# Filler matmuls on the tensor engine around the start-up phase and the second norm

A Trainium2 kernel in raw Bass, reviewed for correctness before it was run.

## The reference

~~~python
import math
import jax, jax.numpy as jnp
from jax import lax
import numpy as np
D_MODEL = 2048
BATCH = 1
SEQ = 256
DEPTH = 1
N_Q_HEADS = 16
N_KV_HEADS = 4
HEAD_DIM = 64
WINDOW = 128
ATTN_BLOCK = 128
N_BUCKETS = 32
MAX_DISTANCE = 128
GLA_HEADS = 4
GLA_DK = D_MODEL // 2 // GLA_HEADS
GLA_DV = D_MODEL // GLA_HEADS
GLA_LOWRANK = 16
GLA_NORMALIZER = 16.0
GLA_CHUNK = 64
D_FF = 5632
CONV_WIDTH = 3
EPS = 1e-6
NEG_INF = -1e30
ATTN_Q_W = N_Q_HEADS * HEAD_DIM
ATTN_KV_W = N_KV_HEADS * HEAD_DIM
GLA_K_W = GLA_HEADS * GLA_DK
GLA_V_W = GLA_HEADS * GLA_DV
IN_SPLITS = (ATTN_Q_W, ATTN_KV_W, ATTN_KV_W, GLA_K_W, GLA_K_W, GLA_V_W, GLA_V_W, GLA_LOWRANK, D_MODEL, D_MODEL)
D_IN = sum(IN_SPLITS)
kernel_name = "hybrid_swa_sink_gla_convffn_adaln"
def rms_norm(x, gain):
    xf = x.astype(jnp.float32)
    y = xf * lax.rsqrt(jnp.mean(xf * xf, axis=-1, keepdims=True) + EPS)
    return (y * gain.astype(jnp.float32)).astype(x.dtype)
def modulate(h, shift, scale):
    return h * (1 + scale[:, None, :]) + shift[:, None, :]
def t5_bucket(dist):
    max_exact = N_BUCKETS // 2
    d = jnp.maximum(dist, 0)
    large = max_exact + (jnp.log(jnp.maximum(d, 1).astype(jnp.float32) / max_exact)
                         / math.log(MAX_DISTANCE / max_exact) * (N_BUCKETS - max_exact)).astype(jnp.int32)
    large = jnp.minimum(large, N_BUCKETS - 1)
    return jnp.where(d < max_exact, d, large)
def sliding_window_attention(q, k, v, q_gain, k_gain, sinks, rel_bias_table):
    B, S = q.shape[0], q.shape[1]
    nb = S // ATTN_BLOCK
    G = N_Q_HEADS // N_KV_HEADS
    f32 = jnp.float32
    q = rms_norm(q, q_gain)
    k = rms_norm(k, k_gain)
    qb = q.reshape(B, nb, ATTN_BLOCK, N_KV_HEADS, G, HEAD_DIM)
    def band(t):
        tb = t.reshape(B, nb, ATTN_BLOCK, N_KV_HEADS, HEAD_DIM)
        prev = jnp.pad(tb, ((0, 0), (1, 0), (0, 0), (0, 0), (0, 0)))[:, :-1]
        return jnp.concatenate([prev, tb], axis=2)
    kb, vb = band(k), band(v)
    scores = jnp.einsum('bnqhgd,bnkhd->bhgnqk', qb, kb, preferred_element_type=f32) * (HEAD_DIM ** -0.5)
    i = jnp.arange(ATTN_BLOCK)[:, None]
    j = jnp.arange(2 * ATTN_BLOCK)[None, :]
    dist = i + ATTN_BLOCK - j
    in_window = (dist >= 0) & (dist < WINDOW)
    first_block = (jnp.arange(nb) == 0)[:, None, None]
    valid = in_window[None] & ~(first_block & (j < ATTN_BLOCK)[None])
    bias = rel_bias_table[t5_bucket(dist)].astype(f32)
    bias = bias.transpose(2, 0, 1).reshape(N_KV_HEADS, G, 1, ATTN_BLOCK, 2 * ATTN_BLOCK)
    scores = jnp.where(valid, scores + bias, NEG_INF)
    sink = sinks.astype(f32).reshape(N_KV_HEADS, G, 1, 1, 1)
    m = jnp.maximum(jnp.max(scores, axis=-1, keepdims=True), sink)
    p = jnp.exp(scores - m)
    probs = p / (jnp.sum(p, axis=-1, keepdims=True) + jnp.exp(sink - m))
    out = jnp.einsum('bhgnqk,bnkhd->bnqhgd', probs.astype(vb.dtype), vb)
    return out.reshape(B, S, ATTN_Q_W).astype(q.dtype)
def gated_linear_attention(q, k, v, gk_log, out_gate, o_gain):
    B, S = q.shape[0], q.shape[1]
    nc = S // GLA_CHUNK
    C = GLA_CHUNK
    f32 = jnp.float32
    def chunk(t):
        return t.astype(f32).reshape(B, nc, C, GLA_HEADS, t.shape[-1]).transpose(0, 3, 1, 2, 4)
    qc = chunk(q) * (GLA_DK ** -0.5)
    kc = chunk(k)
    vc = chunk(v)
    g = jnp.cumsum(chunk(gk_log), axis=3)
    g_last = g[:, :, :, -1:, :]
    q_dec = qc * jnp.exp(g)
    k_inv = kc * jnp.exp(-g)
    k_to_end = kc * jnp.exp(g_last - g)
    causal = jnp.tril(jnp.ones((C, C), dtype=bool))
    A = jnp.where(causal, jnp.einsum('bhnid,bhnjd->bhnij', q_dec, k_inv), 0.0)
    o_intra = jnp.einsum('bhnij,bhnjv->bhniv', A, vc)
    def step(state, inp):
        qd, kte, vv, decay = inp
        o = jnp.einsum('bhcd,bhdv->bhcv', qd, state)
        state = decay[..., None] * state + jnp.einsum('bhcd,bhcv->bhdv', kte, vv)
        return state, o
    xs = (jnp.moveaxis(q_dec, 2, 0), jnp.moveaxis(k_to_end, 2, 0), jnp.moveaxis(vc, 2, 0),
          jnp.moveaxis(jnp.exp(g_last[:, :, :, 0, :]), 2, 0))
    state0 = jnp.zeros((B, GLA_HEADS, GLA_DK, GLA_DV), f32)
    _, o_inter = lax.scan(step, state0, xs)
    o = o_intra + jnp.moveaxis(o_inter, 0, 2)
    o = o.transpose(0, 2, 3, 1, 4).reshape(B, S, GLA_HEADS, GLA_DV)
    o = rms_norm(o, o_gain) * jax.nn.silu(out_gate.astype(f32))
    return o.reshape(B, S, GLA_V_W).astype(q.dtype)
def conv_ffn(h, w_up, conv_w, conv_b, w_down):
    S = h.shape[1]
    u = h @ w_up
    up = jnp.pad(u, ((0, 0), (CONV_WIDTH - 1, 0), (0, 0)))
    y = conv_b
    for tap in range(CONV_WIDTH):
        y = y + conv_w[tap] * up[:, tap:tap + S]
    a, b = jnp.split(y, 2, axis=-1)
    return (jax.nn.silu(a) * b) @ w_down
def setup_inputs(seed: int = 0) -> dict:
    key = jax.random.key(seed)
    ks = jax.random.split(key, 24)
    f32 = jnp.float32
    L, D = DEPTH, D_MODEL
    def nrm(k, shape, scale):
        return jax.random.normal(k, shape, f32) * scale
    return {
        "x": nrm(ks[0], (BATCH, SEQ, D), 1.0),
        "c": nrm(ks[1], (BATCH, D), 1.0),
        "rel_bias_table": nrm(ks[2], (N_BUCKETS, N_Q_HEADS), 0.5),
        "w_ada": nrm(ks[3], (L, D, 6 * D), D ** -0.5),
        "b_ada": nrm(ks[4], (L, 6 * D), 0.02),
        "norm1_gain": 1.0 + nrm(ks[5], (L, D), 0.02),
        "w_in": nrm(ks[6], (L, D, D_IN), D ** -0.5),
        "q_norm_gain": 1.0 + nrm(ks[7], (L, HEAD_DIM), 0.02),
        "k_norm_gain": 1.0 + nrm(ks[8], (L, HEAD_DIM), 0.02),
        "attn_sinks": nrm(ks[9], (L, N_Q_HEADS), 0.5),
        "w_gk_up": nrm(ks[10], (L, GLA_LOWRANK, GLA_K_W), GLA_LOWRANK ** -0.5),
        "b_gk": nrm(ks[11], (L, GLA_K_W), 0.02),
        "gla_norm_gain": 1.0 + nrm(ks[12], (L, GLA_DV), 0.02),
        "w_branch_attn": nrm(ks[13], (L, ATTN_Q_W, D), ATTN_Q_W ** -0.5),
        "w_branch_gla": nrm(ks[14], (L, GLA_V_W, D), GLA_V_W ** -0.5),
        "w_out": nrm(ks[15], (L, D, D), D ** -0.5),
        "norm2_gain": 1.0 + nrm(ks[16], (L, D), 0.02),
        "w_ffn_up": nrm(ks[17], (L, D, 2 * D_FF), D ** -0.5),
        "ffn_conv_w": nrm(ks[18], (L, CONV_WIDTH, 2 * D_FF), CONV_WIDTH ** -0.5),
        "ffn_conv_b": nrm(ks[19], (L, 2 * D_FF), 0.02),
        "w_ffn_down": nrm(ks[20], (L, D_FF, D), D_FF ** -0.5),
    }
def reference(x, c, rel_bias_table, w_ada, b_ada, norm1_gain, w_in, q_norm_gain, k_norm_gain,
              attn_sinks, w_gk_up, b_gk, gla_norm_gain, w_branch_attn, w_branch_gla, w_out,
              norm2_gain, w_ffn_up, ffn_conv_w, ffn_conv_b, w_ffn_down):
    B, S = x.shape[0], x.shape[1]
    offsets = []
    acc = 0
    for width in IN_SPLITS[:-1]:
        acc += width
        offsets.append(acc)
    c_act = jax.nn.silu(c)
    for l in range(DEPTH):
        mod = c_act @ w_ada[l] + b_ada[l]
        shift1, scale1, gate1, shift2, scale2, gate2 = jnp.split(mod, 6, axis=-1)
        h = modulate(rms_norm(x, norm1_gain[l]), shift1, scale1)
        proj = h @ w_in[l]
        aq, ak, av, gq, gk, gv, gr, glr, ga, gb = jnp.split(proj, offsets, axis=-1)
        y_attn = sliding_window_attention(
            aq.reshape(B, S, N_Q_HEADS, HEAD_DIM),
            ak.reshape(B, S, N_KV_HEADS, HEAD_DIM),
            av.reshape(B, S, N_KV_HEADS, HEAD_DIM),
            q_norm_gain[l], k_norm_gain[l], attn_sinks[l], rel_bias_table)
        gk_log = jax.nn.log_sigmoid((glr @ w_gk_up[l] + b_gk[l]).astype(jnp.float32)) / GLA_NORMALIZER
        y_gla = gated_linear_attention(
            gq.reshape(B, S, GLA_HEADS, GLA_DK),
            gk.reshape(B, S, GLA_HEADS, GLA_DK),
            gv.reshape(B, S, GLA_HEADS, GLA_DV),
            gk_log.reshape(B, S, GLA_HEADS, GLA_DK),
            gr.reshape(B, S, GLA_HEADS, GLA_DV),
            gla_norm_gain[l])
        merged = (jax.nn.sigmoid(ga) * (y_attn @ w_branch_attn[l])
                  + jax.nn.sigmoid(gb) * (y_gla @ w_branch_gla[l]))
        x = x + gate1[:, None, :] * (merged @ w_out[l])
        h2 = modulate(rms_norm(x, norm2_gain[l]), shift2, scale2)
        x = x + gate2[:, None, :] * conv_ffn(h2, w_ffn_up[l], ffn_conv_w[l], ffn_conv_b[l], w_ffn_down[l])
    return x
_drawn_inputs = setup_inputs
def setup_inputs(seed=0):
    import zlib
    import numpy as np
    out = dict(_drawn_inputs(seed))
    spreads = {}
    factors = {'norm1_gain': 5.208,
     'q_norm_gain': 8.0,
     'k_norm_gain': 8.0,
     'attn_sinks': 200.0,
     'b_gk': 8.0,
     'gla_norm_gain': 8.0,
     'norm2_gain': 14.109,
     'ffn_conv_b': 16.573,
     'rel_bias_table': 5.2}
    for name, (base, spread) in spreads.items():
        noise = np.random.default_rng([zlib.crc32(name.encode()), seed]).standard_normal(out[name].shape)
        drawn = base * np.exp(spread * noise) if base else spread * noise
        out[name] = __import__('jax').numpy.asarray(drawn.astype(out[name].dtype))
    for name, factor in factors.items():
        out[name] = (out[name] * factor).astype(out[name].dtype)
    return out
~~~

## The kernel before

This version passed the check below.

Parts that the change does not touch are left out, as marked.

~~~python
from contextlib import ExitStack
import numpy as np
import concourse.bass as bass
from concourse import mybir
F32 = mybir.dt.float32
F32R = mybir.dt.float32r
ALU = mybir.AluOpType
ACT = mybir.ActivationFunctionType
AX = mybir.AxisListType
ds = bass.ds
P = 128
D = 2048
T = 256
KT = D // P
NB = 512
NT = NB // P
HQ, HKV, DH = 16, 4, 64
NBUCKETS, MAXDIST = 32, 128
GH, DK, DV, LR, CH = 4, 256, 512, 16, 64
FF = 5632
FT = FF // P
D_IN = 11792
EPS = 1e-6
MASKED = -1e30
C_AQ, C_AKV, C_GQ, C_GV, C_GR, C_GLR = 0, 1024, 1536, 3584, 5632, 7680
C_GA, C_GB = 7696, 9744
SLOTS = 4
AHEAD = 4
ADA_SLOTS = 4
ADA_W = 1024
ADA_COLS = ADA_W // P
U_GA3 = 24
U_QKV = 32
U_GQK = 56
U_GV = 88
U_GR = 120
U_MERGE = 152
MERGE_UNITS = 8 + 4 + 8
U_WOUT = U_MERGE + 4 * MERGE_UNITS
U_UP = U_WOUT + 32
UP_STEPS = FF // NB
U_DOWN = U_UP + 16 * UP_STEPS
DOWN_UNITS = FT // 2
UNITS = U_DOWN + 4 * DOWN_UNITS
QK_STEPS = ((55, 56, 52), (56, 58, 54), (58, 60, 56))
EARLY = 8
PE_PARTS = ((1, 3), (5, 7), (5, 7), (5, 7), (5, 7), (7,), (7,), (7,))
DVE_PARTS = tuple(tuple(p for p in range(EARLY) if p not in mine) for mine in PE_PARTS)
COLS_BEFORE = tuple(2 * sum(len(p) for p in DVE_PARTS[:q]) for q in range(9))
E_GATE1, E_GATE2 = 4, 8
MOD_TILE = (None, None, 48, 56, 32, 40, 64, 72, 80, 88)
WOUT_EXTRA = ((1, 2, 1, 2), (1, 1, 1, 2), (1, 1, 1, 2), ())
# ... lines 53 to 93 left out
def layer(nc, x, c, rel, w_ada, b_ada, g1, w_in, qg, kg, sinks, wgk, bgk, ggla, wba, wbg, wo, g2,
          w_up, conv_w, conv_b, w_dn, onehot, out):
    rel_dram = nc.dram_tensor("bias_by_distance", (HQ, P + 1, P), F32, kind="Internal").ap()
    ga_dram = nc.dram_tensor("ga_before_shift", (4, P, 2, NB), F32, kind="Internal").ap()
# ... lines 98 to 107 left out
    KB = 1024
# ... lines 109 to 190 left out
    ident = sb("ident", 204, [P, P])
    ones = sb("ones", 204.5, [P, P])
    vec = sb("vec", 205, [P, 5, P])
    def small(name, row, col, shape):
# ... lines 195 to 204 left out
    snkrow = sb("snkrow", 131.25, [1, HQ])
    halves = sb("halves", 130.5, [P, P])
    keep = sb("keep", 133, [P, T])
    at = sb("at", 115, [P, 384])
    psum = nc.alloc_psum_tensor("ps", [P, 8, NB], F32)
    ps = psum[:, 0:4].rearrange("p (b c) (j t) -> p b (c j) t", b=2, t=T)
    b4 = psum[:, 4]
    b56 = psum[:, 5:7].rearrange("p c (j t) -> p (c j) t", t=T)
    b7 = psum[:, 7]
    ps_tok = psum[:, 0:4].rearrange("p (b a) n -> p b a n", b=2)
    b56_tok = psum[:, 5:7]
    modp = b4[:, 0:ADA_COLS]
    rs_b = psum[:, 0, 0:T]
    hi_b4 = b4[:, T:2 * T]
    V_BADA = vec[:, 0, 0:96]
    V_G1 = vec[:, 0, 96:112]
    V_C = vec[:, 0, 112:128]
    V_G2 = vec[:, 1, 88:104]
    V_BGK = vec[:, 1, 104:112]
    V_GG = vec[:, 1, 112:116]
    V_QG = vec[:, 1, 116:117]
    V_KG = vec[:, 1, 117:118]
    with ExitStack() as ctx:
        def sem(name):
            return ctx.enter_context(nc.semaphore(name))
# ... lines 230 to 413 left out
        def _(pool):
            own = Own(pool, pool_own)
            own(pool.memset(ident[:], 1.0))
            own(pool.affine_select(out=ident[:], in_=ident[:], compare_op=ALU.is_equal, fill=0.0, base=0,
                                   pattern=[[-1, P]], channel_multiplier=1))
            own(pool.memset(ones[:], 1.0))
            own(pool.memset(halves[:], 0.0))
            own(pool.memset(halves[0:DH, 0:DH], 1.0))
            own(pool.memset(halves[DH:P, DH:P], 1.0))
            pool.memset(eps[:], EPS).then_inc(consts, 1)
            pool.wait_ge(consts, 1)
# ... lines 425 to 458 left out
        def _(act):
# ... lines 460 to 761 left out
            with act.Fori(0, UP_STEPS) as i:
                for b, cv in enumerate((cva, cvb)):
                    u = Run(U_UP + 8 * b, i, 16)
                    act.wait_ge(used, u.at(8))
                    act.activation(up[:], psum[:, 4 * (1 - b):4 * (2 - b), T:2 * T], ACT.Copy).then_inc(lo_half, 1)
                    for k in range(8):
                        hi(u, 8 + AHEAD + k)
# ... lines 769 to 786 left out
        def _(dve):
            own = Own(dve, dve_own)
            TT, TS, STT = dve.tensor_tensor, dve.tensor_scalar, dve.scalar_tensor_tensor
# ... lines 790 to 1114 left out
                        times_c(a, kt, kt, first=kt == 0)
                        kt += 1
                    if b == 0 and k == AHEAD + 3:
                        merged_lo(3)
                    if b == 3 and k == AHEAD + 5:
                        take_mod(7)
                        dve.wait_ge(mod_ready, 8)
                        own(STT(out=a2[:], in0=mod[:, 4 * KT:5 * KT], scalar=1.0, in1=V_G2, op0=ALU.add, op1=ALU.mult))
                dve.wait_ge(x_back[b], 16)
                dve.wait_ge(mod_ready, 6)
                if b < 3:
                    dve.wait_ge(used, u.at(8))
                    TT(gated[:], ps_tok[:, par], gate1[:, cols].unsqueeze(1).broadcast_to([P, 2, NB]), ALU.mult).then_inc(ps_free[par], 1)
                    dve.wait_ge(ps_free[par], 14 + (b + 1) // 2)
                    TT(x1[:, :, cols], gated[:], x1[:, :, cols], ALU.add).then_inc(x1_done, 1)
                else:
                    dve.wait_ge(wout_half, 1)
                    own(TT(gated[:, 0], ps_tok[:, par, 0], gate1[:, cols], ALU.mult))
                    TT(x1[:, 0, cols], gated[:, 0], x1[:, 0, cols], ALU.add).then_inc(x1_half, 1)
                    dve.wait_ge(used, u.at(8))
                    TT(gated[:, 1], ps_tok[:, par, 1], gate1[:, cols], ALU.mult).then_inc(ps_free[par], 1)
                    dve.wait_ge(ps_free[par], 14 + (b + 1) // 2)
                    TT(x1[:, 1, cols], gated[:, 1], x1[:, 1, cols], ALU.add).then_inc(x1_done, 1)
                dve.wait_ge(x1_done, b + 1)
                if b < 3:
                    lo(u, 7 + AHEAD)
            dve.wait_ge(x1sq_done, 8)
            dve.tensor_reduce(rs2[:], ssq[:], AX.X, ALU.add).then_inc(n2_sum, 1)
            lo(Run(U_WOUT + 24), 7 + AHEAD)
            dve.wait_ge(n2_rstd, 1)
            own(dve.reciprocal(rs2[:], rs2[:]))
            for t in range(2):
                f = TS(diag2[:, t * P:(t + 1) * P], ident[:], rs2[:, t:t + 1], None, ALU.mult)
            f.then_inc(diag2_done, 1)
            def h2_f(pair):
                if pair >= 2:
                    dve.wait_ge(h2_ready, pair - 1)
                dve.wait_ge(x1T_ready, pair // 2 + 1)
                for j in range(2):
                    kt = 2 * pair + j
                    f = STT(out=xr[:, kt % 4], in0=x1T[:, kt], scalar=a2[:, kt:kt + 1], in1=rs_b, op0=ALU.mult, op1=ALU.mult)
                    own.note(f) if j == 0 else f.then_inc(h2f, 1)
            def h2_lo_of(pair):
                dve.wait_ge(h2f, pair + 1)
                dve.wait_ge(h2hi_done, pair + 1)
                for j in range(2):
                    kt = 2 * pair + j
                    f = STT(out=h2[:, kt, 1], in0=xr[:, kt % 4], scalar=mod[:, 3 * KT + kt:3 * KT + kt + 1],
                            in1=h2[:, kt, 0].bitcast(F32), op0=ALU.add, op1=ALU.subtract)
                    own.note(f) if j == 0 else f.then_inc(h2_ready, 1)
            dve.wait_ge(rs_row, 1)
            for pair in range(8):
                h2_f(pair)
                if pair:
                    h2_lo_of(pair - 1)
            h2_lo_of(7)
            for k in range(AHEAD, 8 + AHEAD):
                lo(Run(U_UP), k)
            with dve.Fori(0, UP_STEPS) as i:
                own.enter(i, 2 * 7)
                for b, cv in enumerate((cva, cvb)):
                    par = (1 + b) % 2
                    u = Run(U_UP + 8 * b, i, 16)
                    dve.wait_ge(lo_half, i * 2 + (b + 1))
                    TT(up[:], psum[:, 4 * (1 - b):4 * (2 - b), 0:T], up[:], ALU.add).then_inc(ps_free[par], 1)
                    for k in range(8):
                        lo(u, 8 + AHEAD + k)
                        if k < 2:
                            tiles = (2 * k, 2 * k + 1)
                            dve.wait_ge(cv0, i * 8 + (4 * b + 2 * k + 2))
                            for j in tiles:
                                f = STT(out=cv[:, j, 1:T], in0=up[:, j, 0:T - 1], scalar=vec[:, 3, ds(i * NT + (b * FT + j), 1)],
                                        in1=cv[:, j, 1:T], op0=ALU.mult, op1=ALU.add)
                                own.note(f) if j % 2 == 0 else own(f)
                            for j in tiles:
                                f = STT(out=cv[:, j, 2:T], in0=up[:, j, 0:T - 2], scalar=vec[:, 2, ds(i * NT + (b * FT + j), 1)],
                                        in1=cv[:, j, 2:T], op0=ALU.mult, op1=ALU.add)
                                f.then_inc(cv_done, 1) if j == NT - 1 else own.note(f)
                        if k == 3 and b == 1:
                            dve.wait_ge(cv_done, i * 2 + 2)
                            dve.wait_ge(sil_done, i + 1)
                            TT(cvb[:], cva[:], cvb[:], ALU.mult).then_inc(gf_done, 1)
                        if k == 5 and b == 1:
                            dve.wait_ge(ghi_done, i + 1)
                            TT(g_lo[:, ds(i * NT, NT)], cvb[:], g_hi[:, ds(i * NT, NT)].bitcast(F32), ALU.subtract).then_inc(g_ready, 1)
                own.leave(UP_STEPS)
            def block_out(b):
                cols = slice(b * NB, (b + 1) * NB)
                dve.wait_ge(mod_ready, E_GATE2 + 1 + b // 2)
                for t in range(2):
                    if t == 0:
                        dve.wait_ge(down_half, b + 1)
                    else:
                        dve.wait_ge(used, U_DOWN + (b + 1) * DOWN_UNITS)
                    own(TT(ytmp[:, b % 2, t], psum[:, 2 * ((b + 2) % 4) + t], gate2[:, cols], ALU.mult))
                    TT(outs[:, b, t], ytmp[:, b % 2, t], x1[:, t, cols], ALU.add).then_inc(outs_ready, 1)
            for d in range(8 + AHEAD, 4 * DOWN_UNITS):
                lo(Run(U_DOWN), d)
                n = gate2_tile(d)
                if n is not None:
                    times_c(Run(KT * E_GATE2), n, n % KT, acc_dn, n % KT == 0, ada_dn)
                if d == 28:
                    dve.wait_ge(gate2_in, 16)
                    take_gate(E_GATE2, gate2, 0, (psum[:, 0], psum[:, 1]))
                if d == 33:
                    block_out(0)
                if d == 46:
                    block_out(1)
                if d == 52:
                    take_gate(E_GATE2 + 1, gate2, 1, (psum[:, 2], psum[:, 3]))
                if d == 68:
                    block_out(2)
            block_out(3)
        @block.tensor
        def _(pe):
            def mm(out, lhsT, rhs, start, stop=False):
                return pe.matmul(out, lhsT, rhs, start=start, stop=stop, skip_group_check=True)
            def up_unit(u, k, b):
                pe.wait_ge(lo_done, u.at(k + 1))
                s = u.slot(k)
                for q in range(2):
                    kt = 2 * k + q
                    for j in range(NT):
                        cols = slice(j * P, (j + 1) * P)
                        bank = psum[:, 4 * (1 - b) + j]
                        mm(bank, w_hi[:, s, q, cols], h2[:, kt].rearrange("p a t -> p (a t)"), kt == 0)
                        f = mm(bank[:, T:2 * T], w_lo[:, s, q, cols], h2[:, kt, 0], False, kt == KT - 1)
                f.then_inc(used, 1)
            def token_unit(u, k, out2, xh, xl, last, half_done=None):
                pe.wait_ge(lo_done, u.at(k + 1))
                s = u.slot(k)
                order = [(q, t) for q in range(2) for t in range(2)]
                if half_done is not None:
                    order = [(q, t) for t in range(2) for q in range(2)]
                for q, t in order:
                    kt = 2 * k + q
                    tok = slice(t * P, (t + 1) * P)
                    mm(out2[:, t], xh[:, kt, tok], w_hi[:, s, q], kt == 0)
                    mm(out2[:, t], xl[:, kt, tok], w_hi[:, s, q], False)
                    f = mm(out2[:, t], xh[:, kt, tok], w_lo[:, s, q], False, last and q == 1)
                    if half_done is not None and (q, t) == (1, 0):
                        f.then_inc(half_done, 1)
                f.then_inc(used, 1)
            def unit(u, k, par, xh, xl, last, kind="feature"):
                pe.wait_ge(lo_done, u.at(k + 1))
                s = u.slot(k)
                for q in range(2):
                    kt = 2 * k + q
                    end = last and q == 1
                    if kind in ("feature", "keys+values"):
                        for j in range(NT if kind == "feature" else 2):
                            cols = slice(j * P, (j + 1) * P)
                            o = ps[:, par, j] if par < 2 else b56[:, j]
                            mm(o, w_hi[:, s, q, cols], xh[:, kt], kt == 0 and j % 2 == 0)
                            mm(o, w_hi[:, s, q, cols], xl[:, kt], False)
                            f = mm(o, w_lo[:, s, q, cols], xh[:, kt], False, end)
                    if kind == "keys+values":
                        for t in range(2):
                            o = ps[:, par, 2 + t]
                            tok = slice(t * P, (t + 1) * P)
                            mm(o, xh[:, kt, tok], w_hi[:, s, q, T:2 * T], kt == 0 and t == 0)
                            mm(o, xl[:, kt, tok], w_hi[:, s, q, T:2 * T], False)
                            f = mm(o, xh[:, kt, tok], w_lo[:, s, q, T:2 * T], False, end)
                    if kind == "token":
                        for t in range(2):
                            o = ps_tok[:, par, t]
                            tok = slice(t * P, (t + 1) * P)
                            mm(o, xh[:, kt, tok], w_hi[:, s, q], kt == 0)
                            mm(o, xl[:, kt, tok], w_hi[:, s, q], False)
                            f = mm(o, xh[:, kt, tok], w_lo[:, s, q], False, end)
                f.then_inc(used, 1)
            def free(par, n):
                pe.wait_ge(ps_free[par], n)
            def reduce_mod(e):
                pe.wait_ge(ada_done, (e + 1) * KT)
                if e:
                    pe.wait_ge(mod_ready, e)
                for j in range(ADA_COLS):
                    f = mm(b4[:, j:j + 1], acc[:, j * P:(j + 1) * P], ones[:, 0:1], True, True)
                f.then_inc(mod_red, 1)
            def reduce_early(q):
                for part in PE_PARTS[q]:
                    for r in range(2):
                        reduce_rows(q, part, r)
            def reduce_rows(q, part, r):
                first = part == PE_PARTS[q][0] and r == 0
                if first and q:
                    pe.wait_ge(col_taken, q)
                pe.wait_ge(early_full[part], 16 * (q + 1))
                kt = 2 * part + r
                for j in range(NT):
                    f = mm(b4[:, j:j + 1], early[:, part, r, j * P:(j + 1) * P], cact[:, kt:kt + 1], first and j == 0)
                if r == 1:
                    f.then_inc(col_pe, 1)
            def after_first(n):
                q, step = (n + 6) // 6, n % 6
                if q > 7:
                    return
                rows = [(part, r) for part in PE_PARTS[q] for r in range(2)]
                if step < 4 and step >= 4 - len(rows):
                    reduce_rows(q, *rows[step - 4 + len(rows)])
                if step == 4:
                    sum_early(q)
            def sum_early(q):
                pe.wait_ge(col_done, COLS_BEFORE[q + 1])
                for j in range(NT):
                    f = mm(b4[:, j:j + 1], colacc[:, q % 2, j * P:(j + 1) * P], ones[:, 0:1], False, True)
                f.then_inc(col_sum, 1)
            def spread_mod(e, sums, banks):
                pe.wait_ge(ada_done, (e + 1) * KT)
                pe.wait_ge(mod_ready, e)
                mm(banks[0], ones[:], sums[:, 0:NB], True, True)
                mm(banks[1], ones[:], sums[:, NB:2 * NB], True, True).then_inc(mod_red, 1)
            pe.wait_ge(consts, 1)
            pe.wait_ge(c_in, 16 * 3)
            pe.transpose(b7[:, 0:P], vrows[:, 0, :], ident[:]).then_inc(vec_tr, 1)
            pe.wait_ge(cact_ready, 1)
            reduce_early(0)
            def turn_x(kt):
                pe.wait_ge(xs_done, 2 if kt < 4 else 4)
                if kt == 12:
                    pe.wait_ge(vec_ready, 1)
                if kt == 14:
                    pe.wait_ge(xnT_ready, 4)
                dst = ps[:, kt // 4, kt % 4] if kt < 8 else b56[:, kt - 8] if kt < 12 else b7[:, kt % 2 * T:(kt % 2 + 1) * T]
                for t in range(2):
                    f = pe.transpose(dst[:, t * P:(t + 1) * P], x_tok[:, t, kt * P:(kt + 1) * P], ident[:])
                if kt in (3, 7, 11, 13, 15):
                    f.then_inc(x_tr, 1)
            for kt in range(8):
                turn_x(kt)
            def head_sums(b):
                pe.wait_ge(qk_sq, b + 1)
                if b:
                    free(0, 1)
                if b == 2:
                    pe.wait_ge(qk_rstd, 2)
                for j in range(0, NT if b else 2, 2):
                    dst = ps[:, 0, j:j + 2] if b else b7.rearrange("p (j t) -> p j t", j=2)
                    f = mm(dst, halves[:], sq[:, j:j + 2], True, True)
                f.then_inc(qk_sum, 1)
            def first_unit(n):
                if n < U_GA3:
                    k, b = n // 3, n % 3
                    token_unit(Run(n - k), k, (b56_tok, ps_tok[:, 0], ps_tok[:, 1])[b], h_hi, h_lo, k == 7)
                else:
                    token_unit(Run(U_GA3), n - U_GA3, b56_tok, h_hi, h_lo, n == U_QKV - 1)
            def second_unit(n):
                k, b = second_unit_of(n)
                unit(Run(U_QKV + n - k), k, b, h_hi, h_lo, k == 7, "feature" if b else "keys+values")
            sum_early(0)
            for kt in range(8, 14):
                turn_x(kt)
            for n in range(U_GA3):
                if n % 3 == 0:
                    pe.wait_ge(xa_ready, n // 3 + 1)
                if n < 3:
                    pe.wait_ge(xnT_ready, (3, 1, 2)[n])
                first_unit(n)
                if n == 2:
                    turn_x(14)
                    turn_x(15)
                after_first(n)
            pe.wait_ge(ga_out, 1)
            for n in range(U_GA3, U_QKV):
                first_unit(n)
                if n == 26:
                    pe.wait_ge(vec_in, 16 * 11)
                    for m, r in enumerate((118, 88, 88, 88)):
                        pe.transpose(b7[:, m * P:m * P + r], vrows[0:r, 1 + m, :], ident[0:r, 0:r]).then_inc(vec_tr, 1)
                after_first(n)
            for n in range(24):
                k, b = second_unit_of(n)
                pe.wait_ge(h_ready, k + 1)
                if n < 3:
                    pe.wait_ge(ga_out, n + 2)
                second_unit(n)
                after_first(U_QKV + n)
                if n == 16:
                    pe.wait_ge(misc_in, 16 * 5)
                    pe.wait_ge(vec_ready, 2)
                    mm(b7[0:HQ, 0:P], relt[:], hot[:], True, True).then_inc(rel_ps, 1)
                    mm(b7[:, P:P + HQ], ones[0:1, :], snkrow[:], True, True).then_inc(snk_ps, 1)
                if n == 20:
                    pe.wait_ge(snk_ready, 1)
                    head_sums(0)
                if n == 23:
                    head_sums(1)
            pe.wait_ge(wgl_ready, 1)
            pe.wait_ge(col_taken, 8)
            o = b4[0:LR, T:2 * T]
            for kt in range(KT):
                mm(o, wgl_hi[:, kt], h_hi[:, kt], kt == 0)
                mm(o, wgl_hi[:, kt], h_lo[:, kt], False)
                f = mm(o, wgl_lo[:, kt], h_hi[:, kt], False, kt == KT - 1)
            f.then_inc(glr_ps, 1)
            head_sums(2)
            def scores(g):
                for t in range(NT):
                    half = t % 2
                    rows = slice(DH * half, DH * (half + 1))
                    q = qT[rows, 2 * g + t // 2]
                    kk = (kT if g % 2 == half else kS)[rows, g // 2]
                    mm(b56[:, 2 * half + t // 2], q[:, P:2 * P], kk, True, True)
                    o = b7[:, (t // 2) * P:(t // 2 + 1) * P] if half == 0 else b4[:, T + (t // 2) * P:T + (t // 2 + 1) * P]
                    f = mm(o, q[:, 0:P], kk[:, 0:P], True, True)
                f.then_inc(scored, 1)
            def probs_back(g):
                pe.wait_ge(p_ready, g + 1)
                for t in range(NT):
                    pe.transpose(b7[:, t * P:(t + 1) * P], p0[:, t], ident[:])
                for kb in range(2):
                    for t in range(NT):
                        f = pe.transpose(b56[:, 2 * kb + t // 2, (t % 2) * P:(t % 2 + 1) * P], p1[:, t, kb * P:(kb + 1) * P], ident[:])
                f.then_inc(p_tr, 1)
            def attend(g):
                pe.wait_ge(pt_ready, g + 1)
                for half in range(2):
                    rows = slice(DH * half, DH * (half + 1))
                    vals = [vt[:, kb, g * DH:(g + 1) * DH] for kb in range(2)]
                    probs = [pt[:, n].rearrange("p (h q) -> p h q", q=P)[:, half:NT:2] for n in range(3)]
                    mm(b7[rows, 0:T], vals[0], probs[0], True, True)
                    mm(b7[rows, T:2 * T], vals[0], probs[1], True)
                    f = mm(b7[rows, T:2 * T], vals[1], probs[2], False, True)
                f.then_inc(pv_done, 1)
            for n in range(4):
                par = (1 + n) % 2
                u = Run(U_GQK + 8 * n)
                free(par, (3 + n) // 2 if par == 0 else 1 + n // 2)
                for k in range(8):
                    unit(u, k, par, h_hi, h_lo, k == 7)
                    if n == 2 and k == 4:
                        pe.wait_ge(glrT_sb, 1)
                        pe.wait_ge(qk_rstd, 3)
                        pe.wait_ge(ps_free[0], 2)
                        pe.wait_ge(snk_ready, 1)
                        for m in range(8):
                            if m == 6:
                                pe.wait_ge(z_sb, 4)
                            zp = b56[:, m] if m < 4 else b7[:, (m - 4) * T:(m - 3) * T] if m < 6 else b56[:, m - 6]
                            mm(zp, wgk_s[:, m * P:(m + 1) * P], glrT[:], True, True).then_inc(z_ps, 1)
                    if n == 3 and k == 4:
                        pe.wait_ge(k_swapped, 32)
                        pe.wait_ge(z_sb, 8)
                        scores(0)
            for g in range(4):
                par = (1 + g) % 2
                u = Run(U_GV + 8 * g)
                free(par, (7 + g) // 2)
                for k in range(8):
                    unit(u, k, par, h_hi, h_lo, k == 7, "token")
                    if g == 0 and k == 0:
                        pe.wait_ge(m_ready, 1)
                        reduce_mod(0)
                    if k == 1:
                        probs_back(g)
                    if k == 2:
                        attend(g)
                    if k == 4 and g < 3:
                        pe.wait_ge(ya_ready, g + 1)
                        pe.wait_ge(mod_ready, 1)
                        scores(g + 1)
            for n in range(GH):
                par = (1 + n) % 2
                u = Run(U_GR + 8 * n)
                free(par, 5 + (n + 1) // 2)
                for k in range(2):
                    unit(u, k, par, h_hi, h_lo, False)
                    if n == 0 and k == 0:
                        reduce_mod(1)
                pe.wait_ge(ya_ready, 4)
                pe.wait_ge(gla_ready, n + 1)
                lo64, hi64 = slice(0, CH), slice(CH, P)
                for rows, c0, w, keys, k0, queries, q0 in (
                        (lo64, 0, CH, ki, 0, qd, 0), (lo64, CH, CH, kx, 0, qd, CH), (lo64, 2 * CH, 2 * CH, kx, 0, qx, 0),
                        (lo64, T, CH, ki, 2 * CH, qd, 2 * CH), (lo64, T + CH, CH, kx, 2 * CH, qd, 3 * CH),
                        (hi64, CH, CH, ki, CH, qd, CH), (hi64, 2 * CH, CH, kx, CH, qd, 2 * CH), (hi64, 3 * CH, CH, kx, CH, qx, 2 * CH),
                        (hi64, T + CH, CH, ki, 3 * CH, qd, 3 * CH)):
                    for q in range(2):
                        f = mm(b7[rows, c0:c0 + w], keys[:, q, k0:k0 + CH], queries[:, q, q0:q0 + w], q == 0, q == 1)
                f.then_inc(at_ps, 1)
                for k in range(2, 5):
                    unit(u, k, par, h_hi, h_lo, False)
                pe.wait_ge(at_ready, 2 * n + 2)
                pe.wait_ge(gvh_ready, n + 1)
                for j in range(NT):
                    cols = slice(j * P, (j + 1) * P)
                    mm(b56[:, j], gvh[:, 0, cols], at[:, 0:T], j % 2 == 0)
                    f = mm(b56[:, j, P:T], gvh[:, 1, cols], at[:, T:T + P], False, True)
                f.then_inc(o_ps, 1)
                for k in range(5, 7):
                    unit(u, k, par, h_hi, h_lo, False)
                pe.wait_ge(osq_sum, n + 1)
                pe.wait_ge(mod_ready, 2)
                mm(hi_b4, ones[:], osq[:, 0], True, True).then_inc(oss_ps, 1)
                unit(u, 7, par, h_hi, h_lo, True)
            pe.wait_ge(rsg_ready, 4)
            reduce_mod(2)
            def merged_back(i):
                pe.wait_ge(mrg_ready, i + 1)
                for j in range(NT):
                    for t in range(2):
                        f = pe.transpose(b56[:, j, t * P:(t + 1) * P], mrg[:, t, j * P:(j + 1) * P], ident[:])
                f.then_inc(m_tr, 1)
            for i in range(4):
                first = U_MERGE + i * MERGE_UNITS
                for b, (units, xh, xl) in enumerate(((8, h_hi, h_lo), (4, ya_hi, ya_lo), (8, yg_hi, yg_lo))):
                    n = 3 * i + b
                    par = (1 + n) % 2
                    free(par, 7 + (n + 1) // 2)
                    if b == 2:
                        pe.wait_ge(yg_ready, 4)
                    for k in range(units):
                        token_unit(Run(first), k, ps_tok[:, par], xh, xl, k == units - 1)
                        if b == 0 and k == 1:
                            if i:
                                merged_back(i - 1)
                            pe.wait_ge(diag_ready, i + 1)
                            pe.wait_ge(mod_ready, 3 + i)
                            mm(b4, ones[:], diag[:], True, True).then_inc(ga_row, 1)
                    first += units
                pe.wait_ge(ga_added, i + 1)
                if i in (0, 3):
                    reduce_mod(3 + i)
                else:
                    spread_mod(3 + i, acc, (b4, b7))
            def x1_turn(b):
                pe.wait_ge(x1_done, b + 1)
                if b == 0:
                    pe.wait_ge(m_done, 4)
                elif b < 3:
                    pe.wait_ge(x1T_ready, b)
                for j in range(NT):
                    for t in range(2):
                        cols = slice((NT * b + j) * P, (NT * b + j + 1) * P)
                        f = pe.transpose((ps[:, 1] if b == 3 else b56)[:, j, t * P:(t + 1) * P], x1[:, t, cols], ident[:])
                f.then_inc(x1_tr, 1)
            for b in range(4):
                par = (1 + b) % 2
                u = Run(U_WOUT + 8 * b)
                free(par, 13 + (b + 1) // 2)
                for k in range(8):
                    if b == 0:
                        pe.wait_ge(m_done, 4 if k >= 6 else k // 2 + 1)
                    token_unit(u, k, ps_tok[:, par], m_hi, m_lo, k == 7, wout_half if b == 3 and k == 7 else None)
                    if b and k == 3:
                        x1_turn(b - 1)
                    if b == 0 and k == 1:
                        merged_back(3)
                    if b == 3 and k == 4:
                        reduce_mod(7)
            x1_turn(3)
            pe.wait_ge(diag2_done, 1)
            pe.wait_ge(ps_free[0], 16)
            mm(rs_b, ones[:], diag2[:], True, True).then_inc(rs_row, 1)
            pe.wait_ge(x1T_ready, 3)
            pe.wait_ge(mod_ready, 8)
            with pe.Fori(0, UP_STEPS) as i:
                for b in range(2):
                    par = (1 + b) % 2
                    u = Run(U_UP + 8 * b, i, 16)
                    free(par, i + (15 + b))
                    for k in range(8):
                        if b == 0:
                            pe.wait_ge(h2_ready, k + 1)
                        up_unit(u, k, b)
            for b in range(4):
                u = Run(U_DOWN + DOWN_UNITS * b)
                if b % 2 == 0:
                    pe.wait_ge(ps_free[1 - b // 2], 26 + b // 2)
                if b >= 2:
                    pe.wait_ge(mod_ready, E_GATE2 + b - 1)
                for k in range(DOWN_UNITS):
                    if b == 0 and k % 2 == 0:
                        pe.wait_ge(g_ready, k // 2 + 1)
                    out2 = psum[:, 2 * ((b + 2) % 4):2 * ((b + 2) % 4) + 2]
                    token_unit(u, k, out2, g_hi, g_lo, k == DOWN_UNITS - 1, down_half if k == DOWN_UNITS - 1 else None)
                    if b == 1 and k == 3:
                        pe.wait_ge(ps_free[0], 27)
                        spread_mod(E_GATE2, acc_dn, (psum[:, 0], psum[:, 1]))
                    if b == 2 and k == 3:
                        spread_mod(E_GATE2 + 1, acc_dn, (psum[:, 2], psum[:, 3]))
_INS = ["x", "c", "rel_bias_table", "w_ada", "b_ada", "norm1_gain", "w_in", "q_norm_gain", "k_norm_gain",
        "attn_sinks", "w_gk_up", "b_gk", "gla_norm_gain", "w_branch_attn", "w_branch_gla", "w_out",
        "norm2_gain", "w_ffn_up", "ffn_conv_w", "ffn_conv_b", "w_ffn_down"]
def kernel(**inputs):
    import concourse.bacc as bacc
    from concourse.bass_utils import run_bass_kernel_spmd
    nc = bacc.Bacc("TRN2", target_bir_lowering=False, num_devices=1)
    arrays = {f"in_{name}": np.ascontiguousarray(inputs[name]) for name in _INS}
    arrays["in_onehot"] = one_hot_distances()
    args = [nc.dram_tensor(n, a.shape, mybir.dt.from_np(a.dtype), kind="ExternalInput").ap() for n, a in arrays.items()]
    out = nc.dram_tensor("out", (1, T, D), F32, kind="ExternalOutput").ap()
    layer(nc, *args, out)
    r = run_bass_kernel_spmd(nc, [arrays], core_ids=[0])
    return r.results[0]["out"]
~~~

## The change

The tensor engine idles while it waits for the conditioning vector, the first column sums, the transposed x and the second norm, so its clock falls back to half rate. The change adds a `keep_busy` helper that issues small fp32 matmuls of two constant tiles into a PSUM bank not needed at that moment. Calls are placed at the known waits, so that the real matmuls that follow start on a warm array. Nothing reads the filler results, so the outputs should not change.

~~~diff
--- before.py
+++ after.py
@@ -1228,8 +1228,11 @@
         @block.tensor
         def _(pe):
             def mm(out, lhsT, rhs, start, stop=False):
                 return pe.matmul(out, lhsT, rhs, start=start, stop=stop, skip_group_check=True)
+            def keep_busy(bank, n):
+                for _ in range(n):
+                    mm(bank[:, 0:P], ones[:], halves[:], True, True)
             def up_unit(u, k, b):
                 pe.wait_ge(lo_done, u.at(k + 1))
                 s = u.slot(k)
                 for q in range(2):
@@ -1327,9 +1330,11 @@
                 mm(banks[1], ones[:], sums[:, NB:2 * NB], True, True).then_inc(mod_red, 1)
             pe.wait_ge(consts, 1)
             pe.wait_ge(c_in, 16 * 3)
             pe.transpose(b7[:, 0:P], vrows[:, 0, :], ident[:]).then_inc(vec_tr, 1)
+            keep_busy(psum[:, 3], 8)
             pe.wait_ge(cact_ready, 1)
+            keep_busy(psum[:, 3], 8)
             reduce_early(0)
             def turn_x(kt):
                 pe.wait_ge(xs_done, 2 if kt < 4 else 4)
                 if kt == 12:
@@ -1342,8 +1347,9 @@
                 if kt in (3, 7, 11, 13, 15):
                     f.then_inc(x_tr, 1)
             for kt in range(8):
                 turn_x(kt)
+            keep_busy(psum[:, 5], 6)
             def head_sums(b):
                 pe.wait_ge(qk_sq, b + 1)
                 if b:
                     free(0, 1)
@@ -1362,10 +1368,12 @@
             def second_unit(n):
                 k, b = second_unit_of(n)
                 unit(Run(U_QKV + n - k), k, b, h_hi, h_lo, k == 7, "feature" if b else "keys+values")
             sum_early(0)
+            keep_busy(psum[:, 5], 2)
             for kt in range(8, 14):
                 turn_x(kt)
+            keep_busy(psum[:, 0], 4)
             for n in range(U_GA3):
                 if n % 3 == 0:
                     pe.wait_ge(xa_ready, n // 3 + 1)
                 if n < 3:
@@ -1562,12 +1570,15 @@
                     if b == 0 and k == 1:
                         merged_back(3)
                     if b == 3 and k == 4:
                         reduce_mod(7)
+            keep_busy(b7, 5)
             x1_turn(3)
+            keep_busy(b7, 5)
             pe.wait_ge(diag2_done, 1)
             pe.wait_ge(ps_free[0], 16)
             mm(rs_b, ones[:], diag2[:], True, True).then_inc(rs_row, 1)
+            keep_busy(b7, 10)
             pe.wait_ge(x1T_ready, 3)
             pe.wait_ge(mod_ready, 8)
             with pe.Fori(0, UP_STEPS) as i:
                 for b in range(2):
~~~

## The check

The check is the build for the chip, then a run in the instruction-level simulator with its race detector on. The run must end, and the outputs must be finite and agree with the reference within bounds. The ways it can end:

A. it passes
B. a data race: two accesses to the same memory (SBUF, PSUM or DRAM) that nothing orders, a PSUM bank conflict among them
C. a semaphore race: a wait that different increments can meet, or an increment or clear that is not ordered with a wait and can change what the wait sees
D. deadlock or hang: instructions wait on each other for ever, whether the build finds the cycle, the simulator stops, or the run times out
E. NaN or inf turns up in an output or on the way
F. wrong values: finite, but they differ from the reference by more than the check allows
G. a read of memory that was never written or still holds another tile's data, or an access out of bounds
H. the build refuses the kernel: no space, an operand or instruction that the hardware rules do not allow, or a check of the builder such as low-precision accumulation
I. the chip stops the program with an error

## The review, before the run

**Helper.** `mm(bank[:, 0:P], ones[:], halves[:], True, True)` writes 128 columns of one bank, and its start flag clears that bank's written-bits. Each call therefore needs a bank with no open accumulation and no unread data in those columns. Its operands must also still be in place. Shapes and dtypes match existing use: `ones` and `halves` are both [P, P], declared the same way, and both already feed matmuls. The calls increment no semaphore, so no count moves, and no deadlock or semaphore race can come from them.

**Operands at the start.** `pe.wait_ge(consts, 1)` precedes the first call. The Pool memsets of `ones` and `halves` come before the `eps` memset that raises `consts`. Safe.

**Bank 3, 8 + 8 matmuls.** Its first real user shown is `turn_x(6)` and `turn_x(7)`, through `ps[:, 1, 2:4]`, later on the same engine. No reader appears before that. Safe.

**Bank 5, 6 + 2 matmuls.** Bank 5 first receives data at `turn_x(8)`, after both calls. `sum_early(0)` works in `b4`. Safe.

**Bank 0, 4 matmuls.** This call follows `turn_x(8..13)` and precedes the loop over `U_GA3`. `turn_x(0)` put x, transposed, into `ps[:, 0, 0]`, which is bank 0, columns 0..255. Its first half sits exactly in the 128 columns the filler overwrites. Another engine copies this data out and raises `xnT_ready`.

The real reuse of banks 0 and 1 is guarded by `pe.wait_ge(xnT_ready, (3, 1, 2)[n])`. For n = 1 the output is `ps_tok[:, 0]`, and the wait is for 1. The filler runs before any `xnT_ready` wait.

The waits between `turn_x(3)`, whose `x_tr` increment releases the reader, and the filler are these:
- `xs_done` ≥ 4 concerns the scaled x that feeds the transposes.
- `col_done` ≥ `COLS_BEFORE[1]` = 2·6 = 12 concerns DVE's work on the modulation rows.
- `vec_ready` ≥ 1 concerns the transposed vectors in `b7`.

None of these is a drain of bank 0. They would order it only if the engine that signals one of them had copied x out, or had waited for that copy itself or through other engines, before signalling. By analogy with `x1T_ready`, which DVE itself waits on, the copy is probably on ACT, while `col_done` comes from DVE. The wait for 12 columns makes an early overwrite unlikely in time, but it creates no order. This is a write after an unordered read, and a bank conflict. If the write came early, x for kt 0, tokens 0..127 would become 64 everywhere.

**Bank 7, 5 + 5 + 10 matmuls.** The last earlier use is `spread_mod(5, acc, (b4, b7))`. `reduce_mod(6)` waits `mod_ready` ≥ 6, so that read has ended. `x1_turn` uses `b56` or `ps[:, 1]`, and `rs_b` is bank 0. The next use is the up loop, on the same engine, with `kt == 0` starting the bank. Safe as a bank.

**`halves` late in the kernel.** It sits at 130.5, beside `snkrow` at 131.25 and `keep` at 133. The constants `ident`, `ones` and `vec` sit at 204 and above. Its last previous reader is `head_sums(2)`, so the low address may be reused by merge, output or FFN buffers. If x1, x1T or h2 covers it, the three late calls read bytes that ACT or DVE are writing. After `rs_row` the h2 writes start while ten fillers are still running. The map is left out, so this stays open. If only `g_hi` or `g_lo` covers it, those writes follow the up matmuls and are ordered. `ident` would have avoided the question.

**Numerics.** Filler values reach no reader, except through the bank 0 overwrite.

**Least trust:** `keep_busy(psum[:, 0], 4)`, ahead of the `xnT_ready` wait. The late reads of `halves` come second.

A 0.27, B 0.61, C 0.01, D 0.01, E 0.02, F 0.05, G 0.02, H 0.005, I 0.005.

Forecast: B.

## The result

The version failed with a data race.

~~~text
PsumBankConflict: PSUM bank conflict (core 0): PE WRITE(ps) and the earlier Activation READ(ps) both use PSUM bank 0, partitions 0-31, and nothing orders them: the earlier instruction is Activation instruction #10 and engine PE is only synchronized with Activation instructions through #9. Two engines may not access one 2048-byte PSUM bank within the same 32-partition quadrant at the same time, reads included and whether or not their bytes overlap (here partitions 0-127 on Activation and 0-127 on PE): the bank is one single-ported RAM per partition and the hardware does not arbitrate. On trn2 the NEFF runs to completion and NRT reports TRAINIUM_NC_ERROR_TYPE_PSUM_COLLISION (NRT_EXEC_COMPLETED_WITH_ERR, code 1004), a colliding read can return corrupted data and a colliding Activation or DVE write is mostly dropped; measured for every pairing of a PE write, an Activation read or write and a DVE read or write in one block, clean across quadrants and across banks. Order the two with a semaphore wait, or put them on different banks. (neuron-cc's scheduler fences such pairs, in a pass concourse does not run; Tile serializes the accesses to each PSUM bank.)
Prior Instruction I-1971 : ACT Activation wait:S[x_tr]>=1 out=[dt.float32@xnT_58_set:[[4096, 128], [1, 1024]]] in=[dt.float32@ps_set:[[4096, 128], [1, 1024]], 0, 1, 0] func=ActivationFunctionType.Copy  update:S[xnT_ready]++1
Current Instruction I-6121 :  PE Matmult out=[dt.float32@ps_set:[[4096, 128], [1, 128]]] in=[dt.float32@halves_142_set:[[128, 128], [1, 128]], dt.float32@ones_129_set:[[128, 128], [1, 128]]] start_tensor_calc=True stop_tensor_calc=True tile_size=(128, 128) tile_position=(0, 0) 
~~~

## The repair

A later version passed the same check. Against the failing version:

~~~diff
--- before.py
+++ after.py
@@ -1225,19 +1225,19 @@
                 if d == 68:
                     block_out(2)
             block_out(3)
         @block.tensor
         def _(pe):
             def mm(out, lhsT, rhs, start, stop=False):
                 return pe.matmul(out, lhsT, rhs, start=start, stop=stop, skip_group_check=True)
             def keep_busy(bank, n):
                 for _ in range(n):
-                    mm(bank[:, 0:P], ones[:], halves[:], True, True)
+                    mm(bank[:, 0:P], ones[:], ident[:], True, True)
             def up_unit(u, k, b):
                 pe.wait_ge(lo_done, u.at(k + 1))
                 s = u.slot(k)
                 for q in range(2):
                     kt = 2 * k + q
                     for j in range(NT):
                         cols = slice(j * P, (j + 1) * P)
                         bank = psum[:, 4 * (1 - b) + j]
                         mm(bank, w_hi[:, s, q, cols], h2[:, kt].rearrange("p a t -> p (a t)"), kt == 0)
@@ -1366,18 +1366,19 @@
                 else:
                     token_unit(Run(U_GA3), n - U_GA3, b56_tok, h_hi, h_lo, n == U_QKV - 1)
             def second_unit(n):
                 k, b = second_unit_of(n)
                 unit(Run(U_QKV + n - k), k, b, h_hi, h_lo, k == 7, "feature" if b else "keys+values")
             sum_early(0)
             keep_busy(psum[:, 5], 2)
             for kt in range(8, 14):
                 turn_x(kt)
+            pe.wait_ge(xnT_ready, 1)
             keep_busy(psum[:, 0], 4)
             for n in range(U_GA3):
                 if n % 3 == 0:
                     pe.wait_ge(xa_ready, n // 3 + 1)
                 if n < 3:
                     pe.wait_ge(xnT_ready, (3, 1, 2)[n])
                 first_unit(n)
                 if n == 2:
                     turn_x(14)
~~~

## Which parts matter

Each of these was run through the same check:

- only the part of the repair at lines 1234 to 1234 (from `mm(bank[:, 0:P], ones[:], halves[:], True, True)`) of the failing version: failed with a data race, as before
- only the part of the repair at lines 1375 to 1375 (from `keep_busy(psum[:, 0], 4)`) of the failing version: read memory that it had not written, or went out of bounds ("RuntimeError: Attempt to read data for sbuf tensor halves_142 (id: 99) accessed memory that's potentially conflicting with /   - gate1_103 (line 111, ")

## Why

**The fault.** The failing line is `keep_busy(psum[:, 0], 4)`, placed after the loop `for kt in range(8, 14)` of `turn_x(kt)`. Each filler matmul writes columns 0..127 of PSUM bank 0.

Bank 0 still has a reader. `turn_x(0)` to `turn_x(3)` put transposed x into `ps[:, 0, 0]` to `ps[:, 0, 3]`. That is 4 × 256 = 1024 fp32 columns, banks 0 and 1. `turn_x(3)` increments `x_tr`. The tool prints the consumer: an Activation Copy with `wait:S[x_tr]>=1`, reading 1024 columns of `ps_set`, bank 0 among them, with `update:S[xnT_ready]++1`.

On the tensor engine, the waits between `turn_x(3)` and the filler are `xs_done` ≥ 4, `col_done` ≥ 12 in `sum_early(0)`, and `vec_ready` ≥ 1 at `kt == 12`. None of them waits for that copy. The tool says PE is synchronized with Activation only through #9, and the copy is #10. PE therefore may write bank 0 while Activation reads it.

The older code had the right order. Its first reuse of banks 0 and 1 is unit n = 1, whose output is `ps_tok[:, 0]`, behind `pe.wait_ge(xnT_ready, (3, 1, 2)[n])`. That wait, and the one of n = 0 for 3 before it, put the later writes of these two banks after the copy. The filler was inserted ahead of all these waits.

**The second fault.** The fillers also read `halves`. The tool reports that a read of `halves_142` touches memory potentially conflicting with `gate1_103`. The three `keep_busy(b7, …)` calls around `x1_turn(3)` come after `gate1` is in use. The printed text does not say which call tripped. Those three are the likely ones, since the first printed read of `gate1` is in the w_out block of DVE.

**The repair.** `pe.wait_ge(xnT_ready, 1)` removes the PSUM race. The copy raises `xnT_ready` when it completes, so the filler can start only after the read has ended. This is a cure: it adds the missing order. It adds no condition to the real work, because unit n = 0 waits for `xnT_ready` ≥ 3 anyway.

Replacing `halves[:]` with `ident[:]` removes the stale read. `ident` is still read by `x1_turn(3)` and by the `diag2` products, and the repaired version passed with it in every call, the last one after both of these included. This too is a cure.

The runs of parts show that both lines are needed. With only `ident`, the data race remains. With only the wait, the run goes further and stops on the read of `halves`. The result first reported comes from the missing wait alone.

**Not settled.** Nothing shown names the wait that orders PE behind Activation #9, or gives the address of `gate1`.

## On a chip

The PSUM race can do harm on a chip. The Trainium skill, on PSUM, says that a TensorE write overlapping a ScalarE read in one bank and quadrant raises a collision error and mostly gives the reader wrong data, and an early filler could also replace part of x with 64. Whether they overlap in time is not shown; the stale read of `halves` looks harmless by the code, since the next use of `b7` starts the bank afresh.

## The review in hindsight

The review forecast B and put it on the call whose matmul the tool's message shows. The deciding step was to map `turn_x(0)` onto bank 0, list every wait between `turn_x(3)` and the filler, and note that the guard `xnT_ready` came only later. It guessed Activation as the reader, which the tool confirms.

It also saw the second fault: `halves` at the low address 130.5, which later buffers might reuse, with `ident` as the way out. It named x1, x1T, h2 and the g buffers as possible covers, while the tool names `gate1`. It could not settle the overlap, since the address map is left out.

One real flaw is in the numbers. It gave G only 0.02 while holding the lifetime of `halves` open. That alone, with the race removed, ends the run as a read of another tensor's bytes. It treated the open question mainly as a race with concurrent writers and did not weigh that bytes already overwritten by a finished, ordered write also fail. B still came first, as the filler on bank 0 runs before the late ones.

## What to carry to other kernels

Work whose result is discarded still occupies its PSUM bank: before inserting it, find the other engines' accesses to that bank, reads and writes, before and after the new place, and check that a wait orders each of them with the new instruction. Check too that the columns it writes hold no unread data and that the bank holds no open accumulation group there. The order is by bank and quadrant, so unused columns of a bank are no excuse.

Check the inputs as well. A constant that was good early may have been overlaid later in a hand-placed memory map, so check that its bytes are still its own at the new reader, and that any later write over them is ordered after that reader.
